# A change to a kernel

A Trainium2 kernel in Tile for eight cores. Each change is traced through the code before it is run; then its result is given, and at the end why.

## The inputs

From the reference program:

~~~python
D_MODEL = 1024
BATCH = 1
SEQ = 2048
DEPTH = 2
DEC_BATCH = 1
DEC_SEQ = 512
PAST_LEN = 128
MIX_WIDTH = D_MODEL
POOL_WIDTH = MIX_WIDTH // 2
ATTN_WIDTH = MIX_WIDTH - POOL_WIDTH
POOL_WINDOWS = (2, 4, 8, 16)
N_POOL_GROUPS = len(POOL_WINDOWS)
POOL_GROUP_DIM = POOL_WIDTH // N_POOL_GROUPS
DIFF_HEAD_DIM = 64
N_HEADS = ATTN_WIDTH // (2 * DIFF_HEAD_DIM)
V_HEAD_DIM = 2 * DIFF_HEAD_DIM
ROPE_THETA = 10000.0
Q_BLOCK = 128
NORM_EPS = 1e-6
SUBLN_EPS = 1e-5
IN_WIDTH = 2 * POOL_WIDTH + 4 * ATTN_WIDTH
SPLIT_POINTS = (POOL_WIDTH, 2 * POOL_WIDTH, 2 * POOL_WIDTH + ATTN_WIDTH,
                2 * POOL_WIDTH + 2 * ATTN_WIDTH, 2 * POOL_WIDTH + 3 * ATTN_WIDTH)
kernel_name = "hybrid_pool_diffattn_encoder"
_drawn_inputs = setup_float32
def setup_float32(seed: int = 0) -> dict:
    key = jax.random.key(0)
    ks = jax.random.split(key, 14)
    f32 = jnp.float32
    return {
        "x_prompt": jax.random.normal(ks[0], (BATCH, SEQ, D_MODEL), f32),
        "x_sample": jax.random.normal(ks[1], (DEC_BATCH, DEC_SEQ, D_MODEL), f32),
        "pre_norm_g": 1.0 + 0.02 * jax.random.normal(ks[2], (DEPTH, D_MODEL), f32),
        "w_in": jax.random.normal(ks[3], (DEPTH, D_MODEL, IN_WIDTH), f32) * D_MODEL ** -0.5,
        "pool_w": jax.random.normal(ks[4], (DEPTH, N_POOL_GROUPS, POOL_GROUP_DIM, POOL_GROUP_DIM), f32) * POOL_GROUP_DIM ** -0.5,
        "pool_scale": 1.0 + 0.02 * jax.random.normal(ks[5], (DEPTH, POOL_WIDTH), f32),
        "lambda_q1": 0.1 * jax.random.normal(ks[6], (DEPTH, DIFF_HEAD_DIM), f32),
        "lambda_k1": 0.1 * jax.random.normal(ks[7], (DEPTH, DIFF_HEAD_DIM), f32),
        "lambda_q2": 0.1 * jax.random.normal(ks[8], (DEPTH, DIFF_HEAD_DIM), f32),
        "lambda_k2": 0.1 * jax.random.normal(ks[9], (DEPTH, DIFF_HEAD_DIM), f32),
        "subln_g": 1.0 + 0.02 * jax.random.normal(ks[10], (DEPTH, V_HEAD_DIM), f32),
        "w_out": jax.random.normal(ks[11], (DEPTH, MIX_WIDTH, D_MODEL), f32) * MIX_WIDTH ** -0.5,
        "post_norm_g": 1.0 + 0.02 * jax.random.normal(ks[12], (DEPTH, D_MODEL), f32),
    }
def setup_float32(seed=0):
    import zlib
    import numpy as np
    out = dict(_drawn_inputs(seed))
    spreads = {}
    factors = {'pool_scale': 3.444, 'lambda_q2': 2.851, 'subln_g': 3.72, 'post_norm_g': 2.752}
    for name, (base, spread) in spreads.items():
        noise = np.random.default_rng([zlib.crc32(name.encode()), seed]).standard_normal(out[name].shape)
        drawn = base * np.exp(spread * noise) if base else spread * noise
        out[name] = __import__('jax').numpy.asarray(drawn.astype(out[name].dtype))
    for name, factor in factors.items():
        out[name] = (out[name] * factor).astype(out[name].dtype)
    return out
def setup_inputs():
    return {k: jnp.asarray(v).astype(jnp.bfloat16) for k, v in setup_float32(0).items()}
~~~

## The kernel

This version passes the check below.

~~~python
import math
from collections import deque
import ml_dtypes
import numpy as np
import concourse.bass as bass
from concourse import mybir
F32 = mybir.dt.float32
BF16 = mybir.dt.bfloat16
I32 = mybir.dt.int32
ACT = mybir.ActivationFunctionType
ALU = mybir.AluOpType
AX = mybir.AxisListType
D = 1024
DEPTH = 2
H = 4
TP = 256
TS = 64
TOK = TP + TS
VW = 516
GROUPS = [list(range(8))]
ROWS = {0: 128, 1: 128, 2: 64}
ZLO, ZHI = 1e-26, 1e26
LN_EPS = 1e-6
def input_shard_spec():
    ranks = ("core_a", "core_b", "hbm")
    return {"x_prompt": (None, ranks, None), "x_sample": (None, ranks, None)}
def _tables():
    inv = (10000.0 ** (-np.arange(0, 64, 2, dtype=np.float32) / np.float32(64))).astype(np.float32)
    dims = np.arange(128) % 32
    cs = np.zeros((8, 128, 2, TOK), np.float32)
    cnt = np.zeros((8, 4, TOK), np.float32)
    for r in range(8):
        pos = np.concatenate([r * TP + np.arange(TP), r * TS + np.arange(TS)]).astype(np.float32)
        ang = inv[dims][:, None] * pos[None, :]
        cs[r, :, 0] = np.cos(ang)
        cs[r, :, 1] = np.sin(ang)
        for g in range(4):
            w = 2 << g
            for lo_, n, s, t0 in ((0, TP, 2048, r * TP), (TP, TS, 512, r * TS)):
                t = t0 + np.arange(n)
                lo = np.clip(t - w // 2, 0, s)
                hi = np.clip(t - w // 2 + w, 0, s)
                cnt[r, g, lo_:lo_ + n] = 1.0 / (hi - lo)
    rot = np.zeros((128, 128), np.float32)
    for m in range(128):
        if m % 64 < 32:
            rot[m + 32, m] = -1.0
        else:
            rot[m - 32, m] = 1.0
    blk = np.zeros((128, 2), np.float32)
    blk[:64, 0] = 1.0
    blk[64:, 1] = 1.0
    consts = np.concatenate([rot, np.eye(128, dtype=np.float32), blk], axis=1)
    return cs, cnt, consts
class _Kernel:
    CH = {"A": (128, 320), "B": (0, 128)}
    def __init__(self, tc, ins, outs):
        self.tc, self.nc, self.ins, self.outs = tc, tc.nc, ins, outs
        cs, cnt, cm = _tables()
        self.cs_d = self.nc.inline_tensor(cs)
        self.cnt_d = self.nc.inline_tensor(cnt.astype(ml_dtypes.bfloat16))
        self.cm_d = self.nc.inline_tensor(cm.astype(ml_dtypes.bfloat16))
    def load_consts(self):
        nc, ins, pool = self.nc, self.ins, self.const
        self.x = pool.tile([128, 3, D], BF16, name="x")
        nc.sync.dma_start(out=self.x[:, 1, :], in_=ins["x_prompt"][0, 128:256, :])
        nc.sync.dma_start(out=self.x[0:64, 2, :], in_=ins["x_sample"][0, :, :])
        nc.sync.dma_start(out=self.x[:, 0, :], in_=ins["x_prompt"][0, 0:128, :])
        cb = pool.tile([128, 258], BF16, name="cb")
        nc.scalar.dma_start(out=cb[:], in_=self.cm_d[:, :])
        self.rot, self.ident = cb[:, 0:128], cb[:, 128:256]
        rows = pool.tile([32, 128], BF16, name="rows")
        nc.vector.memset(rows[:], 0.0)
        nc.scalar.dma_start(out=rows[0:16, :], in_=ins["pre_norm_g"].rearrange("l (a b) -> (l a) b", b=128))
        nc.scalar.dma_start(out=rows[16:24, :], in_=ins["pool_scale"].rearrange("l (a b) -> (l a) b", b=128))
        nc.scalar.dma_start(out=rows[24:26, :], in_=ins["subln_g"][:, :])
        self.w = {}
        self.load_w(0, ("k",))
        self.gpid = nc.gpsimd.partition_id()
        self.cs = pool.tile([128, 2, TOK], F32, name="cs")
        nc.gpsimd.dma_start(out=self.cs[:], in_=self.cs_d[bass.ds(self.gpid, 1), :, :, :].rearrange("o p a t -> p (o a) t"))
        self.load_w(0, ("v", "q", "u"))
        pg = self.ps_pj.tile([128, 32], BF16, name="pg", tag="pj")
        nc.tensor.transpose(pg[:], rows[:], self.ident[0:32, 0:32])
        self.gv = pool.tile([128, 32], F32, name="gv")
        nc.vector.tensor_copy(self.gv[:], pg[:])
        self.vl = pool.tile([128, 3, VW], BF16, name="vl")
        nc.gpsimd.memset(self.vl[:], 1.0)
        self.qz = pool.tile([128, H, 2, TOK], BF16, name="qz")
        nc.gpsimd.memset(self.qz[:], 0.0)
        self.ea = pool.tile([128, 10, 128], BF16, name="ea")
        nc.gpsimd.memset(self.ea[:], 0.0)
        self.nhalf = pool.tile([128, 1], F32, name="nhalf")
        nc.vector.memset(self.nhalf[:], -0.5)
        self.rz = pool.tile([128, DEPTH, 3, H, 2], F32, name="rz")
        nc.gpsimd.memset(self.rz[:], 1.0)
    def late_consts(self):
        nc, ins, pool = self.nc, self.ins, self.const
        lam4 = self.work.tile([128, 4, DEPTH * 64], BF16, name="lam4", tag="tt")
        for i, n in enumerate(("lambda_q1", "lambda_k1", "lambda_q2", "lambda_k2")):
            nc.sync.dma_start(out=lam4[:, i, :], in_=ins[n][:, :].rearrange("l d -> (l d)").partition_broadcast(128))
        self.cnt = pool.tile([128, 4, TOK], BF16, name="cnt")
        nc.gpsimd.dma_start(out=self.cnt[:], in_=self.cnt_d[bass.ds(self.gpid, 1), :, :].rearrange("o g t -> (o g t)").partition_broadcast(128))
        self.pw = pool.tile([128, DEPTH, 4, 128], BF16, name="pw")
        nc.sync.dma_start(out=self.pw[:], in_=ins["pool_w"].rearrange("l g c d -> c l g d"))
        self.load_postg(0)
        self.subg = pool.tile([128, DEPTH], F32, name="subg")
        prod = self.work.tile([128, 2, DEPTH, 64], F32, name="lprod", tag="tt")
        nc.vector.tensor_tensor(prod[:, 0], lam4[:, 0, :].rearrange("p (l d) -> p l d", l=DEPTH), lam4[:, 1, :].rearrange("p (l d) -> p l d", l=DEPTH), op=ALU.mult)
        nc.vector.tensor_tensor(prod[:, 1], lam4[:, 2, :].rearrange("p (l d) -> p l d", l=DEPTH), lam4[:, 3, :].rearrange("p (l d) -> p l d", l=DEPTH), op=ALU.mult)
        ls = pool.tile([128, 2, DEPTH], F32, name="ls")
        nc.vector.reduce_sum(ls[:], prod[:], axis=AX.X)
        le = pool.tile([128, 2, DEPTH], F32, name="le")
        nc.scalar.activation(le[:], ls[:], ACT.Exp)
        self.nlam = pool.tile([128, DEPTH], F32, name="nlam")
        nc.vector.tensor_tensor(self.nlam[:], le[:, 1], le[:, 0], op=ALU.subtract)
        for l in range(DEPTH):
            li = 0.8 - 0.6 * math.exp(-0.3 * l)
            nc.vector.tensor_scalar(self.nlam[:, l:l + 1], self.nlam[:, l:l + 1], -li, None, op0=ALU.add)
            nc.vector.tensor_scalar(self.subg[:, l:l + 1], self.gv[:, 24 + l:25 + l], 0.5 * (1.0 - li), None, op0=ALU.mult)
        self.pscale = pool.tile([128, DEPTH * 4], F32, name="pscale")
        nc.vector.tensor_scalar(self.pscale[:], self.gv[:, 16:24], 0.5, None, op0=ALU.mult)
    def load_postg(self, l):
        self.postg = self.const.tile([128, D], BF16, name="postg", tag="postg")
        self.nc.sync.dma_start(out=self.postg[:], in_=self.ins["post_norm_g"][l, :].partition_broadcast(128))
    def load_w(self, l, names, after=None):
        nc, ins = self.nc, self.ins
        cols = {"u": 0, "zp": 512, "q": 1024, "k": 1536, "v": 2048, "za": 2560}
        for n in names:
            t = self.wpool.tile([128, 8, 512], BF16, name="w_" + n, tag="w", bufs=6)
            if n in ("o0", "o1"):
                c = 512 * int(n[1])
                src = ins["w_out"][l, :, c:c + 512]
            else:
                src = ins["w_in"][l, :, cols[n]:cols[n] + 512]
            d = nc.sync.dma_start(out=t[:], in_=src.rearrange("(k p) n -> p k n", p=128))
            if after is not None:
                self.tc.add_manual_dep(d.ins, after.ins.name, mybir.DependencyInfo(mybir.DependencyClass.Sync, mybir.DependencyReason.DATA), reason="exchange first")
            self.w[n] = t
    def fill(self, us):
        if self.hold > 0:
            self.hold -= us + 0.55
            return
        self.debt += us
        while self.debt > 0 and self.fq:
            c = self.step(self.fq, True)
            self.debt = self.debt - c if c >= 0 else 0
    def step(self, q, stream=False):
        try:
            c = next(q[0])
        except StopIteration:
            q.popleft()
            return 0.0
        if c >= 0:
            return c
        if stream:
            self.hold = -c
            return -1.0
        w = -c
        while w > 0 and self.fq2:
            w -= max(0.0, self.step(self.fq2))
        return 0.0
    def drain(self):
        self.hold = self.debt = 0
        while self.fq:
            self.step(self.fq)
    def drain2(self):
        while self.fq2:
            self.step(self.fq2)
    def run(self, *gens):
        for g in gens:
            self.fq.append(g)
        self.drain()
    def rstd(self, out, mean, shift):
        self.nc.vector.tensor_scalar(out, mean, shift, None, op0=ALU.add)
        self.nc.gpsimd.tensor_tensor(out, out, self.nhalf[0:out.shape[0], :], op=ALU.pow)
    def stats(self, t, n, rs, me):
        nc = self.nc
        m = ROWS[t]
        s = slice(512 * n, 512 * n + 512)
        junk = self.work.tile([128, 512], BF16, name="junk", tag="junk")
        ms = self.small.tile([128, 1], F32, name="ms")
        nc.scalar.activation(junk[0:m], self.x[0:m, t, s], ACT.Square, scale=1.0 / 32.0, accum_out=ms[0:m])
        if n == 0:
            nc.vector.tensor_scalar(me[0:m], ms[0:m], LN_EPS, None, op0=ALU.add)
        else:
            self.rstd(rs[0:m], ms[0:m], me[0:m])
    def prenorm(self, l, t):
        nc = self.nc
        m = ROWS[t]
        if l == 0:
            rs = self.small.tile([128, 1], F32, name="rs")
            me = self.small.tile([128, 1], F32, name="me")
            self.stats(t, 0, rs, me)
            self.stats(t, 1, rs, me)
            self.prs[t] = rs
        h = self.work.tile([128, D], BF16, name="h", tag="h")
        nc.vector.tensor_scalar(h[0:m], self.x[0:m, t, :], self.prs[t][0:m], None, op0=ALU.mult)
        yield -0.6
        pt = self.ps_pj.tile([128, 8, 128], BF16, name="pt", tag="pj")
        for k in range(8):
            nc.tensor.transpose(pt[:, k, 0:m], h[0:m, k * 128:(k + 1) * 128], self.ident[0:m, 0:m])
        a, b = t * 128, t * 128 + m
        g = self.gv[:, 8 * l:8 * l + 8]
        nc.vector.tensor_tensor(self.hT[:, 0:5, a:b], pt[:, 0:5, 0:m], g[:, 0:5].unsqueeze(2).to_broadcast([128, 5, m]), op=ALU.mult)
        for k in range(5, 8):
            nc.scalar.mul(self.hT[:, k, a:b], pt[:, k, 0:m], g[:, k:k + 1])
        if t == 2:
            nc.vector.tensor_copy(self.hT[:, :, 320:384], self.hT[:, :, 256:320])
        yield -0.8
    def proj(self, n, j, a, b):
        ps = self.ps_pj.tile([128, TOK], F32, name="p" + n, tag="pj")[:, 0:b - a]
        for k in range(8):
            self.nc.tensor.matmul(ps, self.w[n][:, k, j * 128:(j + 1) * 128], self.hT[:, k, a:b], start=(k == 0), stop=(k == 7))
            if k % 2 and k < 7:
                yield (b - a) / 975.0
        return ps
    def rope1(self, n, j, a, b):
        nc = self.nc
        w = b - a
        ps = yield from self.proj(n, j, a, b)
        kb = self.work.tile([128, TOK], BF16, name="kb", bufs=3)[:, 0:w]
        nc.scalar.copy(kb, ps)
        t1 = self.work.tile([128, TOK], F32, name="t1", tag="f320", bufs=4)[:, 0:w]
        nc.vector.tensor_tensor(t1, ps, self.cs[:, 0, a:b], op=ALU.mult)
        return kb, t1
    def rope2(self, kb, t1, a, b, dsts):
        nc = self.nc
        w = b - a
        pr = self.ps_pj.tile([128, TOK], F32, name="pr", tag="pj")[:, 0:w]
        nc.tensor.matmul(pr, self.rot, kb, start=True, stop=True)
        t2 = self.work.tile([128, TOK], F32, name="t2", tag="f320", bufs=4)[:, 0:w]
        nc.vector.tensor_tensor(t2, pr, self.cs[:, 1, a:b], op=ALU.mult)
        r = None
        for p, lo, hi, d in dsts:
            r = nc.vector.tensor_tensor(d, t1[p, lo - a:hi - a], t2[p, lo - a:hi - a], op=ALU.add)
        return r
    def roped(self, n, a, b, dsts):
        prev = None
        for h in range(H):
            cur = yield from self.rope1(n, h, a, b)
            yield (b - a) / 975.0
            if prev is not None:
                self.rope2(*prev, a, b, dsts(h - 1))
                yield (b - a) / 1950.0
            prev = cur
        r = self.rope2(*prev, a, b, dsts(H - 1))
        yield (b - a) / 1950.0
        return r
    def gather(self, every, mine, stream):
        with self.tc.collective(replica_groups=GROUPS, shared_outs=[every], sems=1, stream=stream + self.sfx) as cc:
            (recv,) = cc.sems
            cc.remote_dma_broadcast_einops(every, mine, remote_sem=recv, repeat="R p f -> S p R f")
            cc.wait_inc(recv, 16, acquire=[every])
    def layer_tiles(self):
        self.hT = self.lay.tile([128, 8, 384], BF16, name="hT")
        self.u = self.lay.tile([128, 4, TOK + 32], BF16, name="u")
        self.ed = self.lay.tile([128, 128], BF16, name="ed")
    def span(self, chunks):
        return min(self.CH[c][0] for c in chunks), max(self.CH[c][1] for c in chunks)
    def k_part(self, chunks):
        a, b = self.span(chunks)
        kl = {c: self.lay.tile([128, H, self.CH[c][1] - self.CH[c][0]], BF16, name="kl" + c) for c in chunks}
        yield from self.roped("k", a, b, lambda h: [(slice(0, 128), *self.CH[c], kl[c][:, h, :]) for c in chunks])
        self.kl = kl
        self.k_gather(chunks[0])
    def k_gather(self, c):
        w = self.CH[c][1] - self.CH[c][0]
        self.kt[c] = self.big.tile([128, 8, H, w], BF16, name="kt" + c, bufs=2 if c == "A" else 1)
        self.gather(self.kt[c][:].rearrange("p r h t -> p r (h t)"), self.kl[c][:].rearrange("p h t -> p (h t)"), "k" + c)
    def v_part(self, c):
        nc = self.nc
        for t in ((1, 2) if c == "A" else (0,)):
            ps = self.ps_pj.tile([128, 512], F32, name="pv", tag="pj")
            for k in range(8):
                nc.tensor.matmul(ps[:], self.hT[:, k, t * 128:(t + 1) * 128], self.w["v"][:, k, :], start=(k == 0), stop=(k == 7))
                if k % 2 and k < 7:
                    yield 0.52
            self.v_last = nc.vector.tensor_copy(self.vl[:, t, :].rearrange("p (h e) -> p h e", h=H)[:, :, 0:128], ps[:].rearrange("p (h e) -> p h e", h=H))
            yield 0.52
        n = 2 if c == "A" else 1
        self.va[c] = self.big.tile([128, 8, n * VW], BF16, name="va" + c, bufs=n)
        self.gather(self.va[c][:], self.vl[:, 1:3, :].rearrange("p t f -> p (t f)") if c == "A" else self.vl[:, 0, :], "v" + c)
    def fix_sample(self):
        self.kts = self.lay.tile([128, H, 8, TS], BF16, name="kts")
        self.nc.vector.tensor_copy(self.kts[:].rearrange("p h r t -> p r h t"), self.kt["A"][:, :, :, 128:192])
        va = self.va["A"]
        self.nc.vector.tensor_copy(va[64:128, 0:8:2, VW:], va[64:128, 1:8:2, VW:])
    def q_part(self, chunks):
        a, b = self.span(chunks)
        yield from self.roped("q", a, b, lambda h: [(slice(64 * c, 64 * c + 64), a, b, self.qz[64 * c:64 * c + 64, h, c, a:b]) for c in range(2)])
    def u_part(self, chunks):
        nc = self.nc
        a, b = self.span(chunks)
        for g in range(4):
            ps = yield from self.proj("u", g, a, b)
            hi = min(b, TP)
            nc.scalar.copy(self.u[:, g, 8 + a:8 + hi], ps[:, 0:hi - a])
            if b > TP:
                nc.scalar.copy(self.u[:, g, 24 + TP:24 + TP + TS], ps[:, TP - a:b - a])
            yield (b - a) / 975.0
    def edges(self):
        ed = self.ed[:].rearrange("p (g s e) -> p g s e", g=4, s=4)
        for i, o in enumerate((8, TP, 24 + TP, 16 + TP + TS)):
            self.nc.vector.tensor_copy(ed[:, :, i, :], self.u[:, :, o:o + 8])
        self.gather(self.ea[:, 1:9, :], self.ed[:], "e")
    def halos(self):
        eng, ea = self.nc.gpsimd, self.ea
        eg = lambda d, i: ea[:, bass.ds(self.gpid + d, 1), :].rearrange("p o (g s e) -> p (o g) s e", g=4, s=4)[:, :, i, :]
        eng.tensor_copy(self.u[:, :, 0:8], eg(0, 1))
        eng.tensor_copy(self.u[:, :, 8 + TP:16 + TP], eg(2, 0))
        eng.tensor_copy(self.u[:, :, 16 + TP:24 + TP], eg(0, 3))
        eng.tensor_copy(self.u[:, :, 24 + TOK:32 + TOK], eg(2, 2))
    def pool(self, l):
        nc, u = self.nc, self.u
        self.halos()
        yield 0.0
        n = TOK + 32
        df = self.work.tile([128, 4, TOK], BF16, name="df", bufs=1)
        cur, off, step = u, 0, 1
        for g in range(4):
            nxt = self.work.tile([128, 4 - g, n], BF16, name="s%d" % g, tag="s%d" % (g % 2), bufs=1)
            n -= step
            nc.vector.tensor_tensor(nxt[:, :, 0:n], cur[:, off:, 0:n], cur[:, off:, step:step + n], op=ALU.add)
            w = 2 << g
            for a, b, k in ((0, TP, 8), (TP, TOK, 24)):
                o = a + k - w // 2
                nc.vector.tensor_tensor(df[:, g, a:b], nxt[:, 0, o:o + b - a], self.cnt[:, g, a:b], op=ALU.mult)
            cur, off, step = nxt, 1, step * 2
            yield 0.0
        for a, b, k in ((0, TP, 8), (TP, TOK, 24)):
            nc.vector.tensor_tensor(df[:, :, a:b], df[:, :, a:b], u[:, :, a + k:b + k], op=ALU.subtract)
        yield -1.0
        for g in range(4):
            ps = self.ps_pj.tile([128, TOK], F32, name="po", tag="pj")
            nc.tensor.matmul(ps[:], self.pw[:, l, g, :], df[:, g, :], start=True, stop=True)
            nc.vector.scalar_tensor_tensor(self.mix[:, g, :], ps[:], self.pscale[:, 4 * l + g:4 * l + g + 1], self.szp[:, g, :], op0=ALU.mult, op1=ALU.mult)
            yield 0.16
    def silu(self, n):
        nc = self.nc
        out = self.lay.tile([128, 4, TOK], BF16, name="s" + n)
        setattr(self, "s" + n, out)
        for j in range(4):
            ps = yield from self.proj(n, j, 0, TOK)
            th = self.work.tile([128, TOK], F32, name="th", tag="f320", bufs=4)
            nc.scalar.activation(th[:], ps, ACT.Tanh, scale=0.5)
            nc.vector.scalar_tensor_tensor(out[:, j, :], th[:], 1.0, ps, op0=ALU.add, op1=ALU.mult)
            yield TOK / 975.0
    def finish_head(self, l, h, t, av):
        nc = self.nc
        m = ROWS[t]
        r = self.rz[0:m, l, t, h, :]
        nc.vector.reciprocal(r, av[0:m, :, 128])
        o1 = self.work.tile([128, 128], F32, name="o1")
        nc.vector.tensor_scalar(o1[0:m], av[0:m, 1, 0:128], r[:, 1:2], self.nlam[0:m, l:l + 1], op0=ALU.mult, op1=ALU.mult)
        o = self.work.tile([128, 128], F32, name="o", bufs=3)
        nc.vector.scalar_tensor_tensor(o[0:m], av[0:m, 0, 0:128], r[:, 0:1], o1[0:m], op0=ALU.mult, op1=ALU.add)
        ms = self.small.tile([128, 1], F32, name="ms2")
        jk = self.work.tile([128, 128], BF16, name="jk")
        nc.vector.tensor_tensor_reduce(jk[0:m], o[0:m], o[0:m], 1.0 / 128.0, 0.0, op0=ALU.mult, op1=ALU.add, accum_out=ms[0:m])
        rs = self.small.tile([128, 1], F32, name="rs2")
        self.rstd(rs[0:m], ms[0:m], 1e-5)
        def tail():
            on = self.work.tile([128, 128], BF16, name="on", bufs=12)
            nc.vector.tensor_scalar(on[0:m], o[0:m], rs[0:m], None, op0=ALU.mult)
            self.on[h, t] = on
        self.later.append([2, tail])
    def tick(self, all=False):
        for e in list(self.later):
            e[0] -= 1
            if all or e[0] <= 0:
                e[1]()
                self.later.remove(e)
    def mixin(self, l, t):
        nc = self.nc
        m = ROWS[t]
        self.tick(True)
        pt = self.ps_pj.tile([128, 4, 128], BF16, name="pm", tag="pj")
        for h in range(H):
            nc.tensor.transpose(pt[:, h, 0:m], self.on[h, t][0:m, :], self.ident[0:m, 0:m])
        s = slice(t * 128, t * 128 + m)
        nc.vector.scalar_tensor_tensor(self.mix[:, 4:8, s], pt[:, :, 0:m], self.subg[:, l:l + 1], self.sza[:, :, s], op0=ALU.mult, op1=ALU.mult)
        yield -0.6
    def units(self, ts):
        for t in ts:
            for h in range(H):
                if t == 2:
                    yield t, h, 0, True
                else:
                    for i in range(8):
                        yield t, h, i, i == 7
    def scores(self, u):
        nc = self.nc
        t, h, i, _ = u
        sc = self.ps_sc.tile([128, 512], F32, name="sc", tag="sc")
        if t == 2:
            for j in range(4):
                nc.tensor.matmul(sc[:, j * 128:(j + 1) * 128], self.kts[:, h, 2 * j:2 * j + 2, :].rearrange("p r t -> p (r t)"), self.qz[:, h, :, TP:TOK], start=True, stop=True)
        else:
            for e in range(2):
                k = self.kt["AB"[i // 4]][:, 2 * (i % 4) + e, h, 0:128]
                nc.tensor.matmul(sc[:, e * 256:(e + 1) * 256], k, self.qz[:, h, :, t * 128:(t + 1) * 128], start=True, stop=True)
        pt = self.work.tile([128, 512], BF16, name="pT", bufs=4)
        nc.scalar.activation(pt[:], sc[:], ACT.Exp, scale=0.125)
        return pt
    def values(self, u, pt):
        nc = self.nc
        t, h, i, last = u
        if t == 2:
            av = self.ps_av.tile([128, 2, 129], F32, name="av", tag="av")
            for j in range(4):
                for c in range(2):
                    nc.tensor.matmul(av[0:64, c, :], pt[:, j * 128 + c * 64:j * 128 + c * 64 + 64], self.va["A"][:, 2 * j, VW + h * 129:VW + h * 129 + 129], start=(j == 0 and c == 0), stop=(j == 3), skip_group_check=True)
            return av
        if i == 0:
            self.av = self.ps_av.tile([128, 2, 129], F32, name="av", tag="av")
        for e in range(2):
            va = self.va["AB"[i // 4]][:, 2 * (i % 4) + e, h * 129:h * 129 + 129]
            for c in range(2):
                nc.tensor.matmul(self.av[:, c, :], pt[:, e * 256 + c * 128:e * 256 + c * 128 + 128], va, start=(i == 0 and e == 0 and c == 0), stop=(i == 7 and e == 1), skip_group_check=True)
        return self.av
    def stream(self, l, ts, pace, hooks):
        us = list(self.units(ts))
        pts = [self.scores(us[0]), self.scores(us[1])]
        for n, u in enumerate(us):
            if n + 2 < len(us):
                pts.append(self.scores(us[n + 2]))
            self.fill(pace[u[0]])
            av = self.values(u, pts[n])
            self.tick()
            if u[3]:
                self.finish_head(l, u[1], u[0], av)
                if u[1] == H - 1 and u[0] in hooks:
                    hooks[u[0]]()
    def outproj(self, l, t):
        nc, x = self.nc, self.x
        m = ROWS[t]
        me = self.small.tile([128, 1], F32, name="me")
        rs = self.small.tile([128, 1], F32, name="rs")
        ys = []
        for n in range(2):
            y = self.ps_pj.tile([128, 512], F32, name="y", tag="pj")
            for k in range(8):
                nc.tensor.matmul(y[0:m], self.mix[:, k, t * 128:t * 128 + m], self.w["o%d" % n][:, k, :], start=(k == 0), stop=(k == 7))
                if k % 2 and k < 7:
                    yield 0.52
            junk = self.work.tile([128, 512], BF16, name="junk", tag="junk")
            ms = self.small.tile([128, 1], F32, name="ms")
            nc.scalar.activation(junk[0:m], y[0:m], ACT.Square, scale=1.0 / 32.0, accum_out=ms[0:m])
            if n == 0:
                nc.vector.tensor_scalar(me[0:m], ms[0:m], LN_EPS, None, op0=ALU.add)
            else:
                self.rstd(rs[0:m], ms[0:m], me[0:m])
            ys.append(y)
            yield 0.52
        yield -1.3
        last = l + 1 == DEPTH
        if not last:
            prs = self.small.tile([128, 1], F32, name="prs", bufs=6)
            pme = self.small.tile([128, 1], F32, name="pme")
            self.prs[t] = prs
        for n in range(2):
            s = slice(512 * n, 512 * n + 512)
            tt = self.work.tile([128, 512], F32, name="tt")
            nc.vector.scalar_tensor_tensor(tt[0:m], ys[n][0:m], rs[0:m], self.postg[0:m, s], op0=ALU.mult, op1=ALU.mult)
            nc.vector.tensor_tensor(x[0:m, t, s], tt[0:m], x[0:m, t, s], op=ALU.add)
            if last:
                self.final(t, n)
            else:
                self.stats(t, n, prs, pme)
        yield -2.5
    def final(self, t, n):
        m = ROWS[t]
        s = slice(512 * n, 512 * n + 512)
        fin = self.wpool.tile([128, 8, 512], BF16, name="fin", tag="w", bufs=6)
        self.gather(fin[0:m], self.x[0:m, t, s], "f%d" % n)
        if t < 2:
            dst = self.outs[0][0, :, s].rearrange("(r t p) d -> p t r d", r=8, t=2)[:, t]
        else:
            dst = self.outs[1][0, :, s].rearrange("(r p) d -> p r d", r=8)
        self.nc.sync.dma_start(out=dst, in_=fin[0:m])
    def body(self):
        tc = self.tc
        self.sfx = ""
        self.fq, self.fq2, self.later, self.hold, self.debt = deque(), deque(), [], 0, 0
        self.kt, self.va, self.on, self.prs = {}, {}, {}, {}
        eng = mybir.EngineType
        with tc.sbuf_pool(name="const", bufs=1) as self.const, tc.sbuf_pool(name="wts", bufs=1) as self.wpool, \
                tc.sbuf_pool(name="lay", bufs=1) as self.lay, tc.sbuf_pool(name="big", bufs=1) as self.big, \
                tc.sbuf_pool(name="work", bufs=2) as self.work, tc.sbuf_pool(name="small", bufs=4) as self.small, \
                tc.psum_pool(name="pj", bufs=3) as self.ps_pj, tc.psum_pool(name="sc", bufs=3) as self.ps_sc, \
                tc.psum_pool(name="av", bufs=2) as self.ps_av, tc.manual_schedule(engines={eng.PE, eng.Activation, eng.DVE}):
            self.load_consts()
            self.layer_tiles()
            self.run(self.prenorm(0, 1), self.prenorm(0, 2), self.prenorm(0, 0))
            self.run(self.k_part("AB"), self.v_part("A"))
            self.k_gather("B")
            self.run(self.v_part("B"), self.q_part("AB"), self.u_part("AB"))
            self.load_w(0, ("zp", "za"), after=self.v_last)
            self.late_consts()
            self.edges()
            for l in range(DEPTH):
                last = l + 1 == DEPTH
                self.mix = self.lay.tile([128, 8, TOK], BF16, name="mix")
                self.load_w(l, ("o0", "o1"))
                self.fix_sample()
                self.fq.extend((self.silu("zp"), self.silu("za"), self.pool(l)))
                def after1(l=l, last=last):
                    for t in (2, 1):
                        self.fq.append(self.mixin(l, t))
                        self.fq.append(self.outproj(l, t))
                    if not last:
                        self.fq.append(self.next_a(l + 1))
                self.stream(l, (2, 1, 0), {2: 0.35, 1: 0.35, 0: 0.5}, {1: after1})
                if last:
                    self.run(self.mixin(l, 0), self.outproj(l, 0))
                else:
                    self.drain()
                    self.fq2.extend((self.q_part("A"), self.u_part("A")))
                    self.run(self.mixin(l, 0), self.outproj(l, 0))
                    self.load_w(l + 1, ("zp", "za"))
                    self.load_postg(l + 1)
                    self.run(self.prenorm(l + 1, 0), self.k_part("B"), self.v_part("B"))
                    self.drain2()
                    self.run(self.q_part("B"), self.u_part("B"))
                    self.edges()
    def next_a(self, l):
        self.load_w(l, ("k", "v", "q", "u"))
        self.layer_tiles()
        yield from self.prenorm(l, 2)
        yield from self.prenorm(l, 1)
        yield from self.k_part("A")
        yield from self.v_part("A")
def kernel(tc, ins, outs):
    _Kernel(tc, ins, outs).body()
~~~

## The check

Each version is built for the chip and then run in the instruction-level simulator with its race detector on. The run must end, and the outputs must be finite and agree with the reference within bounds. A version can fail by a data race, a semaphore race, a deadlock, NaN or inf, wrong values, a read of memory that it has not written, or a refusal by the build. The simulator fills memory that was never written with NaN and refuses most reads of bytes that still belong to an earlier tile. Tile gives a tile its slot at its first write; tiles of one tag take their slots in the order in which the code first writes them, while other ready work may be reordered; a deadlock over slots is found when the kernel is built. The race detector takes semaphore waits and drains, with what follows from them, as order. Queue order serves between TensorE's matmuls and transposes, except in the row-tile case below; on another engine it does not order a compute instruction's write after an earlier compute instruction's read, whatever the distance. It also counts as data races, when nothing orders them, two engines on one PSUM bank and 32-partition quadrant, reads included; two matmuls from different row tiles of one tiling mode into one bank and quadrant; and two Pool instructions in which different Q7 cores both read or both write the same 16 partitions, the cores being counted from each operand's start partition. A wait on an engine's compute instruction covers its earlier compute instructions. Most reads of SBUF or PSUM bytes last written under another tensor's name are refused, padding included.

## Change 1, to the kernel above

~~~diff
--- before.py
+++ after.py
@@ -20,7 +20,7 @@
 GROUPS = [list(range(8))]
 ROWS = {0: 128, 1: 128, 2: 64}
 ZLO, ZHI = 1e-26, 1e26
-LN_EPS = 1e-6
+LN_EPS, SUB_EPS = 1e-6, 1e-5
 def input_shard_spec():
     ranks = ("core_a", "core_b", "hbm")
     return {"x_prompt": (None, ranks, None), "x_sample": (None, ranks, None)}
@@ -66,11 +66,10 @@
         nc.sync.dma_start(out=self.x[:, 1, :], in_=ins["x_prompt"][0, 128:256, :])
         nc.sync.dma_start(out=self.x[0:64, 2, :], in_=ins["x_sample"][0, :, :])
         nc.sync.dma_start(out=self.x[:, 0, :], in_=ins["x_prompt"][0, 0:128, :])
+        rows = pool.tile([32, 128], BF16, name="rows")
         cb = pool.tile([128, 258], BF16, name="cb")
         nc.scalar.dma_start(out=cb[:], in_=self.cm_d[:, :])
         self.rot, self.ident = cb[:, 0:128], cb[:, 128:256]
-        rows = pool.tile([32, 128], BF16, name="rows")
-        nc.vector.memset(rows[:], 0.0)
         nc.scalar.dma_start(out=rows[0:16, :], in_=ins["pre_norm_g"].rearrange("l (a b) -> (l a) b", b=128))
         nc.scalar.dma_start(out=rows[16:24, :], in_=ins["pool_scale"].rearrange("l (a b) -> (l a) b", b=128))
         nc.scalar.dma_start(out=rows[24:26, :], in_=ins["subln_g"][:, :])
@@ -81,19 +80,22 @@
         nc.gpsimd.dma_start(out=self.cs[:], in_=self.cs_d[bass.ds(self.gpid, 1), :, :, :].rearrange("o p a t -> p (o a) t"))
         self.load_w(0, ("v", "q", "u"))
         pg = self.ps_pj.tile([128, 32], BF16, name="pg", tag="pj")
-        nc.tensor.transpose(pg[:], rows[:], self.ident[0:32, 0:32])
-        self.gv = pool.tile([128, 32], F32, name="gv")
-        nc.vector.tensor_copy(self.gv[:], pg[:])
-        self.vl = pool.tile([128, 3, VW], BF16, name="vl")
-        nc.gpsimd.memset(self.vl[:], 1.0)
-        self.qz = pool.tile([128, H, 2, TOK], BF16, name="qz")
-        nc.gpsimd.memset(self.qz[:], 0.0)
-        self.ea = pool.tile([128, 10, 128], BF16, name="ea")
-        nc.gpsimd.memset(self.ea[:], 0.0)
         self.nhalf = pool.tile([128, 1], F32, name="nhalf")
         nc.vector.memset(self.nhalf[:], -0.5)
+        self.qz = pool.tile([128, H, 2, TOK], BF16, name="qz")
+        nc.vector.memset(self.qz[:], 0.0)
+        self.vl = pool.tile([128, 3, VW], BF16, name="vl")
+        nc.vector.memset(self.vl[:], 1.0)
+        self.ea = pool.tile([128, 10, 128], BF16, name="ea")
+        nc.vector.memset(self.ea[:], 0.0)
         self.rz = pool.tile([128, DEPTH, 3, H, 2], F32, name="rz")
-        nc.gpsimd.memset(self.rz[:], 1.0)
+        nc.vector.memset(self.rz[:], 1.0)
+        warm = self.ps_av.tile([128, 512], F32, name="warm", tag="av")
+        for i in range(10):
+            nc.tensor.matmul(warm[:], self.qz[:, 0, 0, 0:128], self.qz[:, 0:4, 0, 0:128], start=True, stop=True)
+        nc.tensor.transpose(pg[:, 0:26], rows[0:26, :], self.ident[0:26, 0:26])
+        self.gv = pool.tile([128, 32], F32, name="gv")
+        nc.vector.tensor_copy(self.gv[:, 0:26], pg[:, 0:26])
     def late_consts(self):
         nc, ins, pool = self.nc, self.ins, self.const
         lam4 = self.work.tile([128, 4, DEPTH * 64], BF16, name="lam4", tag="tt")
@@ -167,54 +169,66 @@
     def drain2(self):
         while self.fq2:
             self.step(self.fq2)
+        self.flush_pend()
     def run(self, *gens):
         for g in gens:
             self.fq.append(g)
         self.drain()
-    def rstd(self, out, mean, shift):
-        self.nc.vector.tensor_scalar(out, mean, shift, None, op0=ALU.add)
-        self.nc.gpsimd.tensor_tensor(out, out, self.nhalf[0:out.shape[0], :], op=ALU.pow)
-    def stats(self, t, n, rs, me):
+    def rstd(self, out, mean, eps, part=None):
+        eng = self.nc.gpsimd
+        if part is None:
+            eng.tensor_scalar(out, mean, eps, None, op0=ALU.add)
+        else:
+            eng.tensor_scalar(out, mean, eps, part, op0=ALU.add, op1=ALU.add)
+        eng.tensor_tensor(out, out, self.nhalf[0:out.shape[0], :], op=ALU.pow)
+    def square(self, src, m, acc):
+        junk = self.work.tile([128, 512], BF16, name="junk", tag="junk")
+        self.nc.scalar.activation(junk[0:m], src, ACT.Square, scale=1.0 / 32.0, accum_out=acc)
+    def start_norms(self):
+        nc, x = self.nc, self.x
+        for t in (1, 2, 0):
+            m = ROWS[t]
+            rs = self.small.tile([128, 1], F32, name="prs", bufs=6)
+            ms = self.small.tile([128, 2], F32, name="ms")
+            junk = self.work.tile([128, D], BF16, name="junk0", tag="h")
+            if t == 2:
+                nc.vector.tensor_tensor_reduce(junk[0:m], x[0:m, t, :], x[0:m, t, :], 1.0 / D, 0.0, op0=ALU.mult, op1=ALU.add, accum_out=ms[0:m, 0:1])
+            else:
+                nc.scalar.activation(junk[0:m], x[0:m, t, :], ACT.Square, scale=1.0 / 32.0, accum_out=ms[0:m, 0:1])
+            self.rstd(rs[0:m], ms[0:m, 0:1], LN_EPS)
+            self.prs[t] = rs
+    def prenorm(self, l, t):
         nc = self.nc
         m = ROWS[t]
-        s = slice(512 * n, 512 * n + 512)
-        junk = self.work.tile([128, 512], BF16, name="junk", tag="junk")
-        ms = self.small.tile([128, 1], F32, name="ms")
-        nc.scalar.activation(junk[0:m], self.x[0:m, t, s], ACT.Square, scale=1.0 / 32.0, accum_out=ms[0:m])
-        if n == 0:
-            nc.vector.tensor_scalar(me[0:m], ms[0:m], LN_EPS, None, op0=ALU.add)
-        else:
-            self.rstd(rs[0:m], ms[0:m], me[0:m])
-    def prenorm(self, l, t):
-        nc = self.nc
-        m = ROWS[t]
-        if l == 0:
-            rs = self.small.tile([128, 1], F32, name="rs")
-            me = self.small.tile([128, 1], F32, name="me")
-            self.stats(t, 0, rs, me)
-            self.stats(t, 1, rs, me)
-            self.prs[t] = rs
         h = self.work.tile([128, D], BF16, name="h", tag="h")
         nc.vector.tensor_scalar(h[0:m], self.x[0:m, t, :], self.prs[t][0:m], None, op0=ALU.mult)
-        yield -0.6
+        yield -0.4
         pt = self.ps_pj.tile([128, 8, 128], BF16, name="pt", tag="pj")
         for k in range(8):
             nc.tensor.transpose(pt[:, k, 0:m], h[0:m, k * 128:(k + 1) * 128], self.ident[0:m, 0:m])
         a, b = t * 128, t * 128 + m
         g = self.gv[:, 8 * l:8 * l + 8]
-        nc.vector.tensor_tensor(self.hT[:, 0:5, a:b], pt[:, 0:5, 0:m], g[:, 0:5].unsqueeze(2).to_broadcast([128, 5, m]), op=ALU.mult)
         for k in range(5, 8):
             nc.scalar.mul(self.hT[:, k, a:b], pt[:, k, 0:m], g[:, k:k + 1])
+        nc.vector.tensor_tensor(self.hT[:, 0:5, a:b], pt[:, 0:5, 0:m], g[:, 0:5].unsqueeze(2).to_broadcast([128, 5, m]), op=ALU.mult)
         if t == 2:
             nc.vector.tensor_copy(self.hT[:, :, 320:384], self.hT[:, :, 256:320])
         yield -0.8
     def proj(self, n, j, a, b):
+        if self.y:
+            self.flush_pend()
         ps = self.ps_pj.tile([128, TOK], F32, name="p" + n, tag="pj")[:, 0:b - a]
         for k in range(8):
             self.nc.tensor.matmul(ps, self.w[n][:, k, j * 128:(j + 1) * 128], self.hT[:, k, a:b], start=(k == 0), stop=(k == 7))
+            if k == 3:
+                self.flush_pend()
             if k % 2 and k < 7:
                 yield (b - a) / 975.0
         return ps
+    def flush_pend(self):
+        if self.pend is not None:
+            f, self.pend = self.pend, None
+            f()
     def rope1(self, n, j, a, b):
         nc = self.nc
         w = b - a
@@ -235,18 +249,15 @@
         for p, lo, hi, d in dsts:
             r = nc.vector.tensor_tensor(d, t1[p, lo - a:hi - a], t2[p, lo - a:hi - a], op=ALU.add)
         return r
-    def roped(self, n, a, b, dsts):
-        prev = None
+    def roped(self, n, a, b, dsts, after=None):
         for h in range(H):
-            cur = yield from self.rope1(n, h, a, b)
+            kb, t1 = yield from self.rope1(n, h, a, b)
+            def rest(h=h, kb=kb, t1=t1):
+                self.rope2(kb, t1, a, b, dsts(h))
+                if h == H - 1 and after is not None:
+                    after()
+            self.pend = rest
             yield (b - a) / 975.0
-            if prev is not None:
-                self.rope2(*prev, a, b, dsts(h - 1))
-                yield (b - a) / 1950.0
-            prev = cur
-        r = self.rope2(*prev, a, b, dsts(H - 1))
-        yield (b - a) / 1950.0
-        return r
     def gather(self, every, mine, stream):
         with self.tc.collective(replica_groups=GROUPS, shared_outs=[every], sems=1, stream=stream + self.sfx) as cc:
             (recv,) = cc.sems
@@ -261,9 +272,8 @@
     def k_part(self, chunks):
         a, b = self.span(chunks)
         kl = {c: self.lay.tile([128, H, self.CH[c][1] - self.CH[c][0]], BF16, name="kl" + c) for c in chunks}
-        yield from self.roped("k", a, b, lambda h: [(slice(0, 128), *self.CH[c], kl[c][:, h, :]) for c in chunks])
         self.kl = kl
-        self.k_gather(chunks[0])
+        yield from self.roped("k", a, b, lambda h: [(slice(0, 128), *self.CH[c], kl[c][:, h, :]) for c in chunks], lambda: self.k_gather(chunks[0]))
     def k_gather(self, c):
         w = self.CH[c][1] - self.CH[c][0]
         self.kt[c] = self.big.tile([128, 8, H, w], BF16, name="kt" + c, bufs=2 if c == "A" else 1)
@@ -274,16 +284,19 @@
             ps = self.ps_pj.tile([128, 512], F32, name="pv", tag="pj")
             for k in range(8):
                 nc.tensor.matmul(ps[:], self.hT[:, k, t * 128:(t + 1) * 128], self.w["v"][:, k, :], start=(k == 0), stop=(k == 7))
+                if k == 1:
+                    self.flush_pend()
                 if k % 2 and k < 7:
                     yield 0.52
-            self.v_last = nc.vector.tensor_copy(self.vl[:, t, :].rearrange("p (h e) -> p h e", h=H)[:, :, 0:128], ps[:].rearrange("p (h e) -> p h e", h=H))
+            self.v_last = nc.scalar.copy(self.vl[:, t, :].rearrange("p (h e) -> p h e", h=H)[:, :, 0:128], ps[:].rearrange("p (h e) -> p h e", h=H))
             yield 0.52
         n = 2 if c == "A" else 1
         self.va[c] = self.big.tile([128, 8, n * VW], BF16, name="va" + c, bufs=n)
         self.gather(self.va[c][:], self.vl[:, 1:3, :].rearrange("p t f -> p (t f)") if c == "A" else self.vl[:, 0, :], "v" + c)
-    def fix_sample(self):
+    def fix_k(self):
         self.kts = self.lay.tile([128, H, 8, TS], BF16, name="kts")
         self.nc.vector.tensor_copy(self.kts[:].rearrange("p h r t -> p r h t"), self.kt["A"][:, :, :, 128:192])
+    def fix_v(self):
         va = self.va["A"]
         self.nc.vector.tensor_copy(va[64:128, 0:8:2, VW:], va[64:128, 1:8:2, VW:])
     def q_part(self, chunks):
@@ -330,7 +343,11 @@
             yield 0.0
         for a, b, k in ((0, TP, 8), (TP, TOK, 24)):
             nc.vector.tensor_tensor(df[:, :, a:b], df[:, :, a:b], u[:, :, a + k:b + k], op=ALU.subtract)
-        yield -1.0
+        self.df = df
+        yield 0.0
+    def pool_mix(self, l):
+        nc, df = self.nc, self.df
+        self.flush_pend()
         for g in range(4):
             ps = self.ps_pj.tile([128, TOK], F32, name="po", tag="pj")
             nc.tensor.matmul(ps[:], self.pw[:, l, g, :], df[:, g, :], start=True, stop=True)
@@ -359,7 +376,7 @@
         jk = self.work.tile([128, 128], BF16, name="jk")
         nc.vector.tensor_tensor_reduce(jk[0:m], o[0:m], o[0:m], 1.0 / 128.0, 0.0, op0=ALU.mult, op1=ALU.add, accum_out=ms[0:m])
         rs = self.small.tile([128, 1], F32, name="rs2")
-        self.rstd(rs[0:m], ms[0:m], 1e-5)
+        self.rstd(rs[0:m], ms[0:m], SUB_EPS)
         def tail():
             on = self.work.tile([128, 128], BF16, name="on", bufs=12)
             nc.vector.tensor_scalar(on[0:m], o[0:m], rs[0:m], None, op0=ALU.mult)
@@ -371,16 +388,19 @@
             if all or e[0] <= 0:
                 e[1]()
                 self.later.remove(e)
-    def mixin(self, l, t):
+    def mixin(self, l, t, heads):
         nc = self.nc
         m = ROWS[t]
-        self.tick(True)
+        self.flush_pend()
+        lo, n = heads[0], len(heads)
+        while any((h, t) not in self.on for h in heads):
+            self.tick()
         pt = self.ps_pj.tile([128, 4, 128], BF16, name="pm", tag="pj")
-        for h in range(H):
-            nc.tensor.transpose(pt[:, h, 0:m], self.on[h, t][0:m, :], self.ident[0:m, 0:m])
+        for h in heads:
+            nc.tensor.transpose(pt[:, h - lo, 0:m], self.on.pop((h, t))[0:m, :], self.ident[0:m, 0:m])
         s = slice(t * 128, t * 128 + m)
-        nc.vector.scalar_tensor_tensor(self.mix[:, 4:8, s], pt[:, :, 0:m], self.subg[:, l:l + 1], self.sza[:, :, s], op0=ALU.mult, op1=ALU.mult)
-        yield -0.6
+        nc.vector.scalar_tensor_tensor(self.mix[:, 4 + lo:4 + lo + n, s], pt[:, 0:n, 0:m], self.subg[:, l:l + 1], self.sza[:, lo:lo + n, s], op0=ALU.mult, op1=ALU.mult)
+        yield -0.5
     def units(self, ts):
         for t in ts:
             for h in range(H):
@@ -430,45 +450,60 @@
             self.tick()
             if u[3]:
                 self.finish_head(l, u[1], u[0], av)
-                if u[1] == H - 1 and u[0] in hooks:
-                    hooks[u[0]]()
-    def outproj(self, l, t):
+                if (u[0], u[1]) in hooks:
+                    hooks[u[0], u[1]]()
+    def out_mm(self, t, ks):
+        m = ROWS[t]
+        if ks[0] == 0:
+            self.y[t] = [None, None]
+        for n in range(2):
+            if ks[0] == 0:
+                self.y[t][n] = self.ps_pj.tile([128, 512], F32, name="y", tag="pj")
+            for i, k in enumerate(ks):
+                self.nc.tensor.matmul(self.y[t][n][0:m], self.mix[:, k, t * 128:t * 128 + m], self.w["o%d" % n][:, k, :], start=(k == 0), stop=(k == 7))
+                if i % 2:
+                    yield 0.52
+            if ks[-1] == 7:
+                if n == 0:
+                    self.oms[t] = self.small.tile([128, 2], F32, name="oms")
+                self.square(self.y[t][n][0:m], m, self.oms[t][0:m, n:n + 1])
+    def out_norm(self, l, t):
         nc, x = self.nc, self.x
         m = ROWS[t]
-        me = self.small.tile([128, 1], F32, name="me")
         rs = self.small.tile([128, 1], F32, name="rs")
-        ys = []
-        for n in range(2):
-            y = self.ps_pj.tile([128, 512], F32, name="y", tag="pj")
-            for k in range(8):
-                nc.tensor.matmul(y[0:m], self.mix[:, k, t * 128:t * 128 + m], self.w["o%d" % n][:, k, :], start=(k == 0), stop=(k == 7))
-                if k % 2 and k < 7:
-                    yield 0.52
-            junk = self.work.tile([128, 512], BF16, name="junk", tag="junk")
-            ms = self.small.tile([128, 1], F32, name="ms")
-            nc.scalar.activation(junk[0:m], y[0:m], ACT.Square, scale=1.0 / 32.0, accum_out=ms[0:m])
-            if n == 0:
-                nc.vector.tensor_scalar(me[0:m], ms[0:m], LN_EPS, None, op0=ALU.add)
-            else:
-                self.rstd(rs[0:m], ms[0:m], me[0:m])
-            ys.append(y)
-            yield 0.52
-        yield -1.3
+        self.rstd(rs[0:m], self.oms[t][0:m, 1:2], LN_EPS, self.oms[t][0:m, 0:1])
+        yield -1.8
         last = l + 1 == DEPTH
-        if not last:
-            prs = self.small.tile([128, 1], F32, name="prs", bufs=6)
-            pme = self.small.tile([128, 1], F32, name="pme")
-            self.prs[t] = prs
         for n in range(2):
             s = slice(512 * n, 512 * n + 512)
             tt = self.work.tile([128, 512], F32, name="tt")
-            nc.vector.scalar_tensor_tensor(tt[0:m], ys[n][0:m], rs[0:m], self.postg[0:m, s], op0=ALU.mult, op1=ALU.mult)
+            nc.vector.scalar_tensor_tensor(tt[0:m], self.y[t][n][0:m], rs[0:m], self.postg[0:m, s], op0=ALU.mult, op1=ALU.mult)
             nc.vector.tensor_tensor(x[0:m, t, s], tt[0:m], x[0:m, t, s], op=ALU.add)
             if last:
                 self.final(t, n)
-            else:
-                self.stats(t, n, prs, pme)
-        yield -2.5
+            if n == 0:
+                yield -1.2
+        del self.y[t]
+        yield -1.2
+        if not last:
+            prs = self.small.tile([128, 1], F32, name="prs", bufs=6)
+            pms = self.small.tile([128, 2], F32, name="pms")
+            self.prs[t] = prs
+            for n in range(2):
+                self.square(x[0:m, t, 512 * n:512 * n + 512], m, pms[0:m, n:n + 1])
+            self.rstd(prs[0:m], pms[0:m, 1:2], LN_EPS, pms[0:m, 0:1])
+            yield -2.0
+    def outproj(self, l, t):
+        yield from self.mixin(l, t, range(H))
+        yield from self.out_mm(t, range(8))
+        yield from self.out_norm(l, t)
+    def out_early(self, l, t):
+        yield from self.mixin(l, t, range(H - 1))
+        yield from self.out_mm(t, range(7))
+    def out_late(self, l, t):
+        yield from self.mixin(l, t, [H - 1])
+        yield from self.out_mm(t, [7])
+        yield from self.out_norm(l, t)
     def final(self, t, n):
         m = ROWS[t]
         s = slice(512 * n, 512 * n + 512)
@@ -483,7 +518,8 @@
         tc = self.tc
         self.sfx = ""
         self.fq, self.fq2, self.later, self.hold, self.debt = deque(), deque(), [], 0, 0
-        self.kt, self.va, self.on, self.prs = {}, {}, {}, {}
+        self.kt, self.va, self.on, self.prs, self.y, self.oms = {}, {}, {}, {}, {}, {}
+        self.pend = None
         eng = mybir.EngineType
         with tc.sbuf_pool(name="const", bufs=1) as self.const, tc.sbuf_pool(name="wts", bufs=1) as self.wpool, \
                 tc.sbuf_pool(name="lay", bufs=1) as self.lay, tc.sbuf_pool(name="big", bufs=1) as self.big, \
@@ -492,38 +528,46 @@
                 tc.psum_pool(name="av", bufs=2) as self.ps_av, tc.manual_schedule(engines={eng.PE, eng.Activation, eng.DVE}):
             self.load_consts()
             self.layer_tiles()
+            self.start_norms()
             self.run(self.prenorm(0, 1), self.prenorm(0, 2), self.prenorm(0, 0))
             self.run(self.k_part("AB"), self.v_part("A"))
             self.k_gather("B")
-            self.run(self.v_part("B"), self.q_part("AB"), self.u_part("AB"))
+            self.run(self.v_part("B"), self.u_part("AB"))
+            self.edges()
             self.load_w(0, ("zp", "za"), after=self.v_last)
+            self.run(self.q_part("AB"))
+            self.fix_k()
+            self.flush_pend()
             self.late_consts()
-            self.edges()
             for l in range(DEPTH):
                 last = l + 1 == DEPTH
                 self.mix = self.lay.tile([128, 8, TOK], BF16, name="mix")
                 self.load_w(l, ("o0", "o1"))
-                self.fix_sample()
-                self.fq.extend((self.silu("zp"), self.silu("za"), self.pool(l)))
+                self.fix_v()
+                self.fq.extend((self.silu("zp"), self.pool(l), self.silu("za"), self.pool_mix(l), self.outproj(l, 2)))
                 def after1(l=l, last=last):
-                    for t in (2, 1):
-                        self.fq.append(self.mixin(l, t))
-                        self.fq.append(self.outproj(l, t))
+                    self.fq.append(self.outproj(l, 1))
                     if not last:
                         self.fq.append(self.next_a(l + 1))
-                self.stream(l, (2, 1, 0), {2: 0.35, 1: 0.35, 0: 0.5}, {1: after1})
+                hooks = {(1, H - 1): after1, (0, H - 2): lambda l=l: self.fq.append(self.out_early(l, 0))}
+                self.stream(l, (2, 1, 0), {2: 0.5, 1: 0.5, 0: 0.5}, hooks)
+                self.drain()
                 if last:
-                    self.run(self.mixin(l, 0), self.outproj(l, 0))
+                    self.run(self.out_late(l, 0))
                 else:
-                    self.drain()
                     self.fq2.extend((self.q_part("A"), self.u_part("A")))
-                    self.run(self.mixin(l, 0), self.outproj(l, 0))
+                    self.run(self.out_late(l, 0))
                     self.load_w(l + 1, ("zp", "za"))
                     self.load_postg(l + 1)
-                    self.run(self.prenorm(l + 1, 0), self.k_part("B"), self.v_part("B"))
+                    self.run(self.prenorm(l + 1, 0))
+                    self.flush_pend()
+                    self.run(self.k_part("B"), self.v_part("B"))
                     self.drain2()
-                    self.run(self.q_part("B"), self.u_part("B"))
+                    self.run(self.u_part("B"))
                     self.edges()
+                    self.run(self.q_part("B"))
+                    self.fix_k()
+                    self.flush_pend()
     def next_a(self, l):
         self.load_w(l, ("k", "v", "q", "u"))
         self.layer_tiles()
~~~

### Trace

1. Inventory, in diff order.
   - `SUB_EPS` is a constant.
   - `rows` loses its memset, and only rows 0:26 are transposed into `pg[:, 0:26]` and copied to `gv[:, 0:26]`.
   - The `qz`, `vl`, `ea` and `rz` memsets move from Pool to VectorE.
   - `warm` is a new PSUM tile, tag `av`, written by ten matmuls.
   - `rstd` runs wholly on Pool, with an optional pointer scalar.
   - `start_norms` adds `junk0` (tag `h`), `prs` and `ms` `[128,2]`.
   - `prenorm` swaps its ACT and DVE evacuations.
   - `pend`/`flush_pend` delays `rope2`, tag `pj`, and `k_gather`.
   - `vl` is evacuated by ACT.
   - `fix_sample` splits into two.
   - `pool` splits, carrying `df`.
   - `mixin` takes heads.
   - `outproj` splits into early and late parts holding `self.y`.
   - `body` is reordered.

2. `rows` without the memset. Three DMAs write rows 0:16, 16:24 and 24:26. The transpose reads `rows[0:26, :]`, so 26 to 31 are never read. Readers of `gv` take `8*l:8*l+8` (0..15), `16:24` and `24 + l` (24, 25), all inside 0:26. The Trainium skill's PSUM page says a 2-byte transpose writes slots in pairs. Count 26 is even and starts at a word, so each element lands at its place.

3. `warm`. `[128,512]` F32 is 2048 bytes, one bank. The PSUM total stays 3 + 3 + 2 = 8 banks. The moving operand `qz[:, 0:4, 0, 0:128]` has 4·128 = 512 columns, zeroed earlier by `nc.vector.memset(self.qz[:], 0.0)`. Does it taint the later `av`? That tile's first matmul has `start=(i == 0 and e == 0 and c == 0)`, clearing the bank's bits on the quadrants written. The c = 1 matmul then overwrites its columns, and all 258 columns read are written. For t = 2 the output covers quadrants 0 and 1, and only `av[0:64]` is read.

4. `rstd`. Operands `ms`, `oms`, `pms` and `rs` are SBUF F32 starting at partition 0, legal for Pool; no PSUM is touched. The in-place `pow` reads what the same core wrote, at start partition 0 on both sides, so no core crosses partitions. The sum with `part` is ms1 + eps + ms0, each a sum over 512 divided by 1024, which equals the old mean.

5. `start_norms`. Tag `h` has two slots. `junk0` for t = 1 (ACT), then t = 2 (DVE), then t = 0 (ACT, into the first slot after its release). `h` for t = 1 on DVE follows the DVE reduce. Each wait points at an earlier emitted instruction. For t = 2 the reduce scale 1/1024 matches; m = 64 limits reads to the loaded `x[0:64, 2, :]`. `prs` holds three here and three in layer 0's `out_norm`, within `bufs=6`.

6. `prenorm` swap. ACT reads `pt[:, 5..7]` and DVE `pt[:, 0:5]` in one 2 KiB bank. Could they collide? Both access one Tile tensor's bank, and Tile serializes two engines on a bank of one tensor. The duplicate copy `hT[:, :, 320:384]` comes after both writers in the code.

7. SBUF space. Fixed pools summed with 32-byte padding:
   - const 27456
   - wts 49152
   - lay 26112
   - big 74048
   - work 35008

   That is 211776. `small` before: `ms, me, rs, ms2, rs2, pme` at 4·32 each plus `prs` 6·32 = 960, total 212736 of about 212,800. After: `ms, rs, ms2, rs2, oms, pms` plus `prs` = 960 again. The `[128,2]` tiles are 8 bytes, still one 32-byte unit. `junk0` is 2048 bytes in a tag of that size. The total is unchanged.

8. `pend` in the first k pass. Head 0: `proj` finds None, then `self.pend = rest`. Head 1: at k = 3 `flush_pend` emits head 0's `rope2`, so `pj` holds `ps` and `pr`, two of three. Head 2 is the same. After head 3 `pend` is set; `v_part` flushes at k = 1, running `after()` → `k_gather("A")`. `self.kl = kl` is set before, and `self.k_gather("B")` follows with both chunks written. No `pend` is overwritten, because every projection of 8 k passes k = 3. The default arguments `h=h, kb=kb, t1=t1` fix the closure.

9. Is head 3 of q flushed before scores? `run(q_part("AB"))`, `fix_k()`, `flush_pend()`, then the loop; likewise after `q_part("B")`. `fix_k` waits on DVE for kA, whose sources were roped long before, so it does not wait on the delayed `rope2`.

10. PSUM slots in the layer change. `out_early` leaves `y0, y1` live, leaving one `pj` slot. `out_late`: `mixin` takes it for `pm`, whose read is emitted before the yield. Then `fq2` starts `q_part("A")`: `if self.y: self.flush_pend()` makes `pr` come before `ps`, never three plus one. `out_mm(t, [7])` allocates nothing. `del self.y[t]` follows both reads.

11. After that, q may stop mid-projection holding one slot. `prenorm`'s `pt` is a second, with readers emitted before its yield. `flush_pend()` clears q's pending head before `k_part("B")`, which uses `ps` and `pr`: three in all. `v_part("B")` has `pv`, `pr` and q's `ps`: also three. `drain2` then resumes q and flushes. No slot cycle appears.

12. Can `while any((h, t) not in self.on ...)` spin? `outproj(l, 2)` sits behind two `silu` generators of about 5.25 each at 0.5 per unit, about 20 units; t = 2 finishes at units 0..3. t = 1 is queued at (1, 3), after `finish_head`. `out_early` is queued at (0, 2), needing heads 0..2; `out_late` runs after the stream. `pop` clears stale keys. `on` has at most 12 tiles per layer, and `bufs=12`.

13. `out_mm` accumulation. k 0..6 in `out_early`, k 7 in `out_late`; each `y` owns a bank, so no other `start` clears its bits. Mix rows 4..6 come from `mixin(range(3))` and row 7 from `[H-1]`, before k 7; rows 0..3 come from `pool_mix`, earlier in `fq`.

14. `edges` follows the full `u` in both layers. `halos` and `pool` follow `edges`. `df` (`bufs=1`) is kept until `pool_mix`, before `next_a` replaces `u`. `fix_v` precedes t = 2 values. `v_last` is now an ACT instruction; the load's dependency points back to an instruction that does not need the load.

15. Weights. Layer 0 `next_a` needs four slots: q, u, zp and za, whose users precede it in `fq`. Layer 1's first four `fin` tiles reuse q, u, zp, za; for the last two, slots are free at the latest when o0, o1 end, whose last matmuls precede `final(0, n)`.

16. Weighing. No unordered access, unwritten read or cycle was found. The riskiest access is the delayed `rope2` taking a `pj` bank beside two held `y` banks, closed by `if self.y: self.flush_pend()`. What remains is the build's acceptance of the Pool `tensor_scalar` with a pointer scalar and the `.ins` of the ACT copy, neither of which a printed line contradicts. The forecast is that it passes.

Verdict before the run: it passes the check (chance of passing: 84 in 100).

### Result

The version passed the check.

## Why change 1 passed

A near version deadlocked:

~~~text
concourse.bass_interp.DeadlockException: Deadlock detected!
Tile postg_1886 (needed by I-1887, InstDMACopy from kernel.py::127) is waiting for a slot of tag 'postg' (without tag= or offset=, a tile's tag is its name) of pool 'const' (bufs=1); all of that tag's slots are held by postg_516.
Tile pr_1766 (needed by I-1767, InstMatmult from kernel.py::243) is waiting for a slot of tag 'pj' of pool 'pj' (bufs=3); all of that tag's slots are held by pq_1761, y_1717, y_1725.
Tile w_o0_2123 (needed by I-2124, InstDMACopy from kernel.py::138) is waiting for a slot of tag 'w' of pool 'wts' (bufs=6); all of that tag's slots are held by w_k_1548, w_q_1552, w_u_1554, w_v_1550, w_za_1884, w_zp_1882.
[cut]
~~~

From that version to this one:

~~~diff
--- before.py
+++ after.py
@@ -216,4 +216,6 @@
         yield -0.8
     def proj(self, n, j, a, b):
+        if self.y:
+            self.flush_pend()
         ps = self.ps_pj.tile([128, TOK], F32, name="p" + n, tag="pj")[:, 0:b - a]
         for k in range(8):
@@ -480,5 +482,8 @@
             if last:
                 self.final(t, n)
-            yield -1.2
+            if n == 0:
+                yield -1.2
+        del self.y[t]
+        yield -1.2
         if not last:
             prs = self.small.tile([128, 1], F32, name="prs", bufs=6)
~~~

The risk is the three `pj` banks in the layer change. `out_early` leaves both `y` tiles live until `out_norm` reads them. While `out_norm` sits at `yield -1.8`, `fq2` runs `q_part("A")` in the one slot left.

Without the added test, head 1's `proj` takes that slot for `pq`. At k = 3 `flush_pend` then emits head 0's `rope2`, which needs `pr`. The near version's message shows this: `pr_1766` waits for tag `pj`, held by `pq_1761`, `y_1717`, `y_1725`.

Likely, the remaining `pq` matmuls stand behind `pr`'s matmul on TensorE. The `y` readers stand behind `rope2`'s VectorE work, since `manual_schedule` covers both engines. Nothing frees a slot. The waits on `postg_1886` and `w_o0_2123` come later in the code and are likely consequences.

Here `if self.y:` followed by `self.flush_pend()` emits `pr` before `ps`. Head 0's bank already has its readers issued, so one slot serves `pr` and then `ps`. `del self.y[t]`, after both `y` reads, ends that mode; whether its omission alone would fail is not run.

The deciding rule, slots granted at first write and in code order within a tag, comes from the stated Tile rules; the holders come from the message. The build finds this deadlock, so nothing reaches a chip.

The trace in hindsight. The forecast was right. Step 10 decided it: it counted two held `y` banks, one free slot, and quoted the line that puts `pr` before `ps`. Step 11 carried the count past `del self.y[t]`.

One step is false in detail, on the safe side. Step 11 lets q stop mid-projection after `del self.y[t]`, holding a `pj` slot that `drain2` later resumes. The waits in `out_late` are 0.5, 1.8, 1.2, 1.2 and 2.0, in all 6.7, while `q_part("A")` and `u_part("A")` need 2 · 16 · 192/975, about 6.3. So q ends within the first 1.2, before the `del`, and `fq2` is empty before `prenorm(l + 1, 0)`; the real slot counts in step 11 are lower than it says.

Step 7's sums recount to 211776 + 960 = 212736 bytes, and step 12's 2 · 5.25 / 0.5 gives 21 units, its "about 20". Step 10's "allocates nothing" holds for `pj`, the subject of that step.

Step 16 left open whether the build accepts the Pool `tensor_scalar` with a pointer scalar and `.ins` on the ACT copy; the pass settles both for the builder and simulator, not for the chip.

To carry over. When a change postpones work that takes a PSUM slot, count the tag's slots at each point where the postponed work may be emitted, including tiles another generator holds across a yield. Check that it is issued before the next tile takes the last slot.
